# A change to a kernel

A Trainium2 kernel in Tile. Each change is traced through the code before it is run; then its result is given, and at the end why.

## The inputs

From the reference program:

~~~python
D_MODEL = 1024
BATCH = 1
SEQ = 256
DEPTH = 2
HEAD_DIM = 64
N_HEADS_TOTAL = D_MODEL // HEAD_DIM
N_HEADS_FOX = N_HEADS_TOTAL // 2
N_HEADS_SB = N_HEADS_TOTAL - N_HEADS_FOX
N_HEADS_SWA = N_HEADS_TOTAL
N_KV_SWA = max(1, N_HEADS_SWA // 8)
WINDOW = 128
Q_BLOCK = 128
ROPE_THETA = 500000.0
ROPE_DIM = HEAD_DIM // 4
D_FF = ((8 * D_MODEL // 3 + 127) // 128) * 128
N_EXPERTS = 8
TOP_K = 2
D_FF_EXPERT = 7 * D_MODEL // 2
D_PLE = 256
LN_EPS = 1e-5
N_EVEN = (DEPTH + 1) // 2
N_ODD = DEPTH // 2
DEEPNORM_ALPHA = (2.0 * DEPTH) ** 0.25
DEEPNORM_BETA = (8.0 * DEPTH) ** -0.25
FOX_W = N_HEADS_FOX * HEAD_DIM
SB_W = N_HEADS_SB * HEAD_DIM
AB_IN = 3 * FOX_W + N_HEADS_FOX + 3 * SB_W
AB_SPLITS = [FOX_W, 2 * FOX_W, 3 * FOX_W, 3 * FOX_W + N_HEADS_FOX,
             3 * FOX_W + N_HEADS_FOX + SB_W, 3 * FOX_W + N_HEADS_FOX + 2 * SB_W]
SWA_IN = (N_HEADS_SWA + 2 * N_KV_SWA) * HEAD_DIM
kernel_name = 'fox_stickbreak_swa_sink_moe_deepnorm_ple'
def setup_inputs(seed: int = 0) -> dict:
    key = jax.random.key(seed)
    ks = jax.random.split(key, 20)
    nrm = lambda k, shape, s: jax.random.normal(k, shape, F32) * s
    return {
        'x': nrm(ks[0], (BATCH, SEQ, D_MODEL), 1.0),
        'p': nrm(ks[1], (DEPTH, BATCH, SEQ, D_PLE), 1.0),
        'ln_mix_g': 1.0 + nrm(ks[2], (DEPTH, D_MODEL), 0.02),
        'ln_mix_b': nrm(ks[3], (DEPTH, D_MODEL), 0.02),
        'ln_ffn_g': 1.0 + nrm(ks[4], (DEPTH, D_MODEL), 0.02),
        'ln_ffn_b': nrm(ks[5], (DEPTH, D_MODEL), 0.02),
        'ab_w_in': nrm(ks[6], (N_EVEN, D_MODEL, AB_IN), D_MODEL ** -0.5),
        'ab_b_f': jax.random.uniform(ks[7], (N_EVEN, N_HEADS_FOX), F32, 1.0, 5.0),
        'ab_w_out': nrm(ks[8], (N_EVEN, FOX_W + SB_W, D_MODEL), (FOX_W + SB_W) ** -0.5 * DEEPNORM_BETA),
        'c_w_qkv': nrm(ks[9], (N_ODD, D_MODEL, SWA_IN), D_MODEL ** -0.5),
        'c_sinks': nrm(ks[10], (N_ODD, N_HEADS_SWA), 1.0),
        'c_w_out': nrm(ks[11], (N_ODD, N_HEADS_SWA * HEAD_DIM, D_MODEL), (N_HEADS_SWA * HEAD_DIM) ** -0.5 * DEEPNORM_BETA),
        'ffn_w_gate_up': nrm(ks[12], (N_EVEN, D_MODEL, 2 * D_FF), D_MODEL ** -0.5),
        'ffn_w_down': nrm(ks[13], (N_EVEN, D_FF, D_MODEL), D_FF ** -0.5 * DEEPNORM_BETA),
        'router_w': nrm(ks[14], (N_ODD, D_MODEL, N_EXPERTS), D_MODEL ** -0.5),
        'router_b': nrm(ks[15], (N_ODD, N_EXPERTS), 0.01),
        'moe_w_gate_up': nrm(ks[16], (N_ODD, N_EXPERTS, D_MODEL, 2 * D_FF_EXPERT), D_MODEL ** -0.5),
        'moe_w_down': nrm(ks[17], (N_ODD, N_EXPERTS, D_FF_EXPERT, D_MODEL), D_FF_EXPERT ** -0.5 * DEEPNORM_BETA),
        'ple_w_gate': nrm(ks[18], (DEPTH, D_MODEL, D_MODEL), D_MODEL ** -0.5),
        'ple_w_proj': nrm(ks[19], (DEPTH, D_PLE, D_MODEL), D_PLE ** -0.5 * 0.5),
    }
def setup_inputs(seed=0):
    import zlib
    import numpy as np
    out = dict(_drawn_inputs(seed))
    spreads = {}
    factors = {'c_sinks': 6.513, 'router_b': 7.297}
    for name, (base, spread) in spreads.items():
        noise = np.random.default_rng([zlib.crc32(name.encode()), seed]).standard_normal(out[name].shape)
        drawn = base * np.exp(spread * noise) if base else spread * noise
        out[name] = __import__('jax').numpy.asarray(drawn.astype(out[name].dtype))
    for name, factor in factors.items():
        out[name] = (out[name] * factor).astype(out[name].dtype)
    return out
~~~

## The kernel

This version passes the check below. Parts that the changes do not touch are left out, as marked.

~~~python
# ... lines 1 to 3 stand in the diff
import concourse.tile as tile
from concourse import mybir
from concourse._compat import with_exitstack
F32 = mybir.dt.float32
F32R = mybir.dt.float32r
BF16 = mybir.dt.bfloat16
I32 = mybir.dt.int32
AF = mybir.ActivationFunctionType
ALU = mybir.AluOpType
AX = mybir.AxisListType
P = 128
S = 256
D = 1024
NB = S // P
DFF = 2816
NE = 8
# ... lines 20 to 23 left out
EPS = 1e-5
# ... lines 25 to 28 left out
def shape_constants():
# ... lines 30 to 43 left out
    for b in range(NB):
        ang = ((b * P + i).astype(np.float32)[:, None] * inv[None, :]).astype(np.float32)
        co, si = np.cos(ang), np.sin(ang)
        c[:, C_ROPE + 32 * b:C_ROPE + 32 * (b + 1)] = np.concatenate([co, co, -si, si], axis=1)
    c[:, C_E8:C_E8 + 8] = (i % 32)[:, None] == np.arange(8)[None, :]
    e = np.arange(NE)
    c[0:8, C_RC:C_RC + 8] = np.eye(8)
    c[:, C_LT:C_LT + 64] = (e[None, :] < e[:, None]).reshape(-1)
    return c
@with_exitstack
def trunk(ctx: ExitStack, tc: tile.TileContext, cst, x, p, ln_mix_g, ln_mix_b, ln_ffn_g, ln_ffn_b, ab_w_in,
# ... lines 55 to 61 stand in the diff
    big = ctx.enter_context(pool("big"))
    rawp = ctx.enter_context(pool("rawp", reuse_waits="tile"))
    psA = ctx.enter_context(pool("psA", 4, space=bass.MemoryType.PSUM))
    psM = ctx.enter_context(pool("psM", 4, space=bass.MemoryType.PSUM))
    sm = ctx.enter_context(pool("sm"))
    HLW = 1024
    TMB = 1
    RB = 8
    TURNS = "2p3p4p5p6ppp107"
    LOOK, LOOKD = 2, 1
    KT = 3
# ... lines 73 to 81 stand in the diff
    def mis():
        return psM.tile([P, 512], F32, tag="mis", name="mis")
    def small(cols, name, bufs=2, dt=F32):
        return sm.tile([P, cols], dt, tag=name, name=name, bufs=bufs)
    def xtile():
        return big.tile([P, D], F32, tag="x", name="x", bufs=2)
    A.preload_act_table_set("natural_log_exp_and_others")
    c = cp.tile([P, C_ATT], F32, name="c")
    A.dma_start(c[:, :P], cst[:, :P])
    xs = [xtile() for _ in range(NB)]
    def load_x(b):
        for n in range(2):
            nc.sync.dma_start(xs[b][:, 512 * n:512 * (n + 1)], x[0, b * P:(b + 1) * P, 512 * n:512 * (n + 1)])
    w_first = [rawp.tile([P, 2048], F32, tag="raw", name="raw", bufs=7) for _ in range(2)]
# ... lines 96 to 99 left out
    load_first(0)
    nc.sync.dma_start(xs[0][:, 512:], x[0, 0:P, 512:])
    for k in range(1, 4):
        load_first(k)
    load_first(4, 4)
    ident = c[:, C_ID:C_ID + P]
    rw = cp.tile([P, 8, NE], F32, name="rw")
    identR = cp.tile([P, P], F32R, name="identR")
    triB = cp.tile([P, P], BF16, name="triB")
    onesB = cp.tile([P, P], BF16, name="onesB")
    V.memset(onesB, 1.0)
# ... lines 111 to 118 stand in the diff
        with after(afterL):
            return h, (eng or V).tensor_tensor(dstL, src, dstH, op=ALU.subtract)
    def rawtile(dt=F32):
        return rawp.tile([P, 2048], dt, tag="raw", name="raw", bufs=7)
    def gemm(hl, lhs, nk, w, col0, width, accs, seg=4, kh=2, korder=None, loaded=None, raws=None):
        segs = []
        k0 = 0
        while k0 < nk:
            n = min(4, nk - k0) if nk - k0 > seg else nk - k0
            segs.append((k0, n))
            k0 += n
        for k0, kn in segs:
            parts = {}
            for r0 in range(k0, k0 + kn, 4):
                rn = min(4, k0 + kn - r0)
                if raws:
                    raw = raws[r0 // 4]
                else:
                    raw = rawtile()
                    d0 = korder[r0] if korder else r0
                    nc.sync.dma_start(
                        raw[:, :rn * width].rearrange("p (k n) -> p k n", n=width),
                        w[d0 * P:(d0 + rn) * P, col0:col0 + width].rearrange("(k p) n -> p k n", p=P))
                step = 1 if raws and r0 == 0 else kh
                for s in range(0, rn, step):
                    m = min(step, rn - s)
                    H = hl.tile([P, HLW], F32R, tag="H", name="H")
                    L = hl.tile([P, HLW], F32R, tag="L", name="L")
                    split(H[:, :m * width], L[:, :m * width], raw[:, s * width:(s + m) * width])
                    for i in range(m):
                        parts[r0 + s + i] = (H[:, i * width:(i + 1) * width], L[:, i * width:(i + 1) * width])
            for b in range(NB):
# ... lines 151 to 153 left out
                for k in range(k0, k0 + kn):
                    H, L = parts[k]
                    for j, (a, W) in enumerate(((0, H), (0, L), (1, H))):
                        T.matmul(accs[b][:, :width], lhs(b, a, k), W,
                                 start=(k == 0 and j == 0), stop=(k == nk - 1 and j == 2))
    def gemm_full(hl, lhs, nk, w, seg=8, kh=2, korder=None):
        accs = [[None, None] for _ in range(NB)]
        for n in range(2):
            ac = [acc() for _ in range(NB)]
            gemm(hl, lhs, nk, w, 512 * n, 512, ac, seg, kh, korder)
            for b in range(NB):
                accs[b][n] = ac[b]
        return accs
    turned = [None]
    def tr4(src, n=4):
        ps = mis()
        for i in range(n):
            turned[0] = T.transpose(ps[:, i * P:(i + 1) * P], src[:, i * P:(i + 1) * P], ident)
        return ps
    def xTtile():
        return big.tile([P, 2, 8, P], F32R, tag="xT", name="xT", bufs=2)
    def tsplit(src, dst, n=8):
        for c0 in range(0, n, 4):
            m = min(4, n - c0)
            ps = tr4(src[:, c0 * P:(c0 + m) * P], m)
            pv = ps[:, :m * P].rearrange("p (k t) -> p k t", t=P)
            last = split(dst[:, 0, c0:c0 + m, :], dst[:, 1, c0:c0 + m, :], pv)
        return last
    def lhs_tok(tiles):
        return lambda b, a, k: tiles[b][:, a, k, :]
    def lnp(g_ap, b_ap):
        g = big.tile([P, D], F32, tag="lng", name="lng", bufs=1)
        bt = big.tile([P, D], F32, tag="lnb", name="lnb", bufs=1)
        nc.sync.dma_start(g, g_ap.broadcast_to([P, D]))
        nc.sync.dma_start(bt, b_ap.broadcast_to([P, D]))
        return g, bt
    def ln(z, o, g, bt, st=None):
        if st is None:
            st = small(12, "st")
            for n in range(2):
                V.bn_stats(st[:, 6 * n:6 * (n + 1)], z[:, 512 * n:512 * (n + 1)])
        mv = small(2, "mv")
        V.bn_aggr(mv, st)
        ve = small(1, "ve")
        V.tensor_scalar(ve, mv[:, 1:2], EPS, None, op0=ALU.add)
        rs = small(1, "rs")
        G.tensor_tensor(rs, ve, mhalf, op=ALU.pow)
        for n in range(2):
            sl = slice(512 * n, 512 * (n + 1))
            V.scalar_tensor_tensor(o[:, sl], z[:, sl], mv[:, 0:1], g[:, sl], op0=ALU.subtract, op1=ALU.mult)
            last = V.scalar_tensor_tensor(o[:, sl], o[:, sl], rs, bt[:, sl], op0=ALU.mult, op1=ALU.add)
        return last
    def resid_ln(b, xo, accs, g, bt):
        st = small(12, "st")
        for n in range(2):
            z = xo[:, 512 * n:512 * (n + 1)]
            V.scalar_tensor_tensor(z, z, ALPHA, accs[n], op0=ALU.mult, op1=ALU.add)
            V.bn_stats(st[:, 6 * n:6 * (n + 1)], z)
        ln(xo, xo, g, bt, st)
        return xo
    mhalf = cp.tile([P, 1], F32, name="mhalf")
    V.memset(mhalf, -0.5)
    def to_xT(tiles):
        r = []
        for b in range(NB):
            t = xTtile()
            tsplit(tiles[b], t)
            r.append(t)
        return r
    def p_prep(layer, hl, pt, pT, HL=None):
        for b in range(NB):
            nc.sync.dma_start(pt[b], p[layer, 0, b * P:(b + 1) * P, :])
            tsplit(pt[b], pT[b], 2)
        w = ple_w_proj[layer].rearrange("(k p) n -> p k n", p=P)
        raw = rawtile()
        nc.sync.dma_start(raw.rearrange("p (k n) -> p k n", n=D), w)
        if HL is None:
            HL = [[hl.tile([P, HLW], F32R, tag=tag, name=tag) for tag in "HL"] for k in range(2)]
        for k in range(2):
            split(*HL[k], raw[:, D * k:D * (k + 1)])
        return pT, HL
    def p_part(prep, b, n, ac):
        pT, HL = prep
        for k in range(2):
            for j, (a, w) in enumerate(((0, 0), (0, 1), (1, 0))):
                T.matmul(ac, pT[b][:, a, k, :], HL[k][w][:, 512 * n:512 * (n + 1)],
                         start=(k == 0 and j == 0), stop=(k == 1 and j == 2))
        return ac
    def p_proj(layer, hl, pt, pT):
        prep = p_prep(layer, hl, pt, pT)
        accs = [[None, None] for _ in range(NB)]
        for n in range(2):
            for b in range(NB):
                accs[b][n] = p_part(prep, b, n, acc())
# ... lines 248 to 252 left out
    def ple_out(b, xt, accs, pp, wp, dst, tag="sg"):
        for n in range(2):
            sl = slice(512 * n, 512 * (n + 1))
            sg = wp.tile([P, 512], F32, tag=tag, name="sg", bufs=2)
# ... lines 257 to 297 left out
    xT = [xTtile()]
# ... lines 299 to 311 left out
    with pool("hl0", 5, side="right") as hl, ExitStack() as es0:
# ... lines 313 to 364 left out
        def sb_b(t, r2):
            ws = []
            for ps, sp in r2:
                kw = dict(start=False, stop=True, skip_group_check=True)
# ... lines 369 to 376 left out
            po = r2[0][0]
# ... lines 378 to 395 left out
        def fox_b(t, r2):
            ws = [soft_b(ps, e, at) for ps, e in r2]
            po = r2[0][0]
# ... lines 399 to 424 left out
        A.activation(t1, t1, AF.Exp, scale=-1.0)
        A.activation(t1, t1, AF.Ln, bias=1.0)
        lf = at.tile([P, NB, 8], F32, name="lf")
        V.scalar_tensor_tensor(lf, fa, 0.0, t1, op0=ALU.min, op1=ALU.subtract)
        lfr = at.tile([P, NB, P], F32, tag="rh", name="lfr", bufs=2)
        G.memset(lfr, 0.0)
        for i, sg in enumerate((-1.0, -1.0, 1.0, 1.0)):
# ... lines 432 to 457 left out
        g, bt = lnp(ln_mix_g[0:1, :], ln_mix_b[0:1, :])
# ... lines 459 to 462 left out
        with pool("ff", 1, reuse_waits="tile") as ff:
            xT = to_xT(xs)
# ... lines 465 to 467 left out
            for f0 in range(0, DFF, 512):
# ... lines 469 to 473 left out
                hT = ff.tile([P, 2, 4, S], F32R, tag="hT", name="hT", bufs=6)
# ... lines 475 to 480 left out
            g, bt = lnp(ln_ffn_g[0:1, :], ln_ffn_b[0:1, :])
            accs = gemm_full(hl, lambda b, a, k: hTs[k // 4][:, a, k % 4, b * P:(b + 1) * P], DFF // P,
                             ffn_w_down[0])
            pt = ff.tile([P, NB, 256], F32, tag="hT", name="pt", bufs=6)
            pT = ff.tile([P, NB, 2, 2, P], F32R, tag="hT", name="pT", bufs=6)
            pacc = p_proj(0, hl, [pt[:, b] for b in range(NB)], [pT[:, b] for b in range(NB)])
            xs = [resid_ln(b, xs[b], accs[b], g, bt) for b in range(NB)]
        with pool("pl", 1, reuse_waits="tile") as pl:
            xT = to_xT(xs)
            pp = pl.tile([P, NB, D], F32, name="pp")
# ... lines 491 to 494 left out
        with pool("at1", 1, reuse_waits="tile") as at:
            xT = to_xT(xs)
# ... lines 497 to 542 left out
            def swa_b(t, r2):
                ws = [soft_b(ps, e, at) for ps, e in r2]
                po = r2[0][0]
# ... lines 546 to 562 left out
            g, bt = lnp(ln_mix_g[1:2, :], ln_mix_b[1:2, :])
# ... lines 564 to 566 left out
        moe = ctx.enter_context(pool("moe", 1, reuse_waits="tile"))
        pm_first = [moe.tile([P, 2, P], F32, tag="pm%d" % b, name="pm", bufs=2) for b in range(NB)]
    hl = ctx.enter_context(pool("hl1", HLB, side="right", reuse_waits="tile"))
    ring = ctx.enter_context(pool("ring", 1, side="right", reuse_waits="tile")) if RB else None
    turn = [0]
    def ringtile(dt=F32):
        i = TURNS[turn[0] % len(TURNS)]
        turn[0] += 1
        if i != "p":
            return ring.tile([P, 2048], dt, tag="raw" + i, name="raw", bufs=1)
        return rawtile(dt)
    [ring.tile([P, 2048], F32, tag="raw%d" % i, name="raw", bufs=1) for i in range(RB)]
    iota = c[:, C_IOTA:C_IOTA + P]
    lt = c[:, C_LT:C_LT + 64].rearrange("p (j i) -> p j i", i=NE)
    mask = cp.tile([P, NB, NE], F32, name="mask")
    maskB = cp.tile([P, NB, NE], BF16, name="maskB")
    order = cp.tile([P, NB, NE], F32, name="order")
    gate = cp.tile([P, NB, NE], F32, name="gate")
    rank = cp.tile([P, NB, NE], F32, name="rank")
# ... lines 586 to 588 left out
    first = [acc() for _ in range(2)]
    def place_first(b):
        return V.tensor_scalar(pm_first[b][:, 0, :], iota, rank[:, b, 0:1], mask[:, b, 0:1], op0=ALU.is_equal, op1=ALU.mult)
    def gather_first(b):
        for k in range(8):
            T.matmul(first[k // 4][:, (k % 4) * P:(k % 4 + 1) * P], xs[b][:, k * P:(k + 1) * P], pm_first[b][:, 0, :],
                     start=(b == 0 and k % 4 == 0), stop=(b == NB - 1), skip_group_check=True)
    made = [None]
    def wsplit(src, n, *after, eng=None):
        H = hl.tile([P, HLW], F32R, tag="H", name="H")[:, :n]
        L = hl.tile([P, HLW], F32R, tag="L", name="L")[:, :n]
        made[0] = split(H, L, src, *after, eng=eng)
        return H, L
    cols = [slice(FQ * q, min(FQ * (q + 1), FE)) for q in range(4)]
    chunks = [(c_.stop - c_.start) // P for c_ in cols]
    def fetch_(dst, src):
        with after(queued[0]):
            queued[0] = nc.sync.dma_start(dst, src)
    queued = [None]
    def load_gu(dst, e, q, k, s=slice(0, 2)):
# ... lines 609 to 611 left out
    for i, tag in AHEAD:
        if tag == "raw":
            t = ringtile()
        elif tag == "HL":
            t = [hl.tile([P, HLW], F32, tag=g, name="raw0") for g in "HL"]
        elif tag == "lng":
            t = [big.tile([P, D], F32, tag=g, name="raw0", bufs=1) for g in ("lng", "lnb")]
        elif tag == "xlo":
            t = [moe.tile([P, D], F32, tag="xlo", name="raw0", bufs=2) for g in range(2)]
        elif tag == "h":
            t = [moe.tile([P, FQ], F32, tag=g, name="raw0", bufs=1) for g in ("h", "ys")]
        else:
            t = moe.tile([P, 2048], F32, tag="hT", name="raw0", bufs=1)
# ... lines 625 to 631 left out
    def early(i, afterH, afterL):
        prepared[0, 0, i // 2, i % 2] = wsplit(ahead[0, i // 2][i % 2], FQ, afterH, afterL)
        return made[0]
    prepared = {}
    for b in range(NB):
        t = big.tile([P, 2, 8, P], F32, tag="xT", name="xTf", bufs=2)
        for k0 in range(0, 8, 4):
            ps = tr4(xs[b][:, k0 * P:(k0 + 4) * P])
            with after(h0 if b else None):
                A.copy(t[:, 0, k0:k0 + 4, :], ps.rearrange("p (k t) -> p k t", t=P))
        ps = mis()
        for k in range(8):
            q = T.matmul(ps[0:NE, 0:P], rw[:, k, :], t[:, 0, k, :], start=(k == 0), stop=(k == 7))
        turned_in.append(A.copy(lgT[0:NE, :], ps[0:NE, 0:P]))
        T.matmul(ps[:, P:P + NE], lgT, c[0:64, C_RC:C_RC + NE], start=True, stop=True)
        lps.append(ps)
        if b == 0:
            h0 = early(0, turned_in[0], None)[0]
    for b in range(NB):
        ps = lps[b]
        lg = small(NE, "lg")
        V.tensor_copy(lg, ps[:, P:P + NE])
        lgs.append(lg)
        li = lg[:, None, :].to_broadcast([P, NE, NE])
        lj = lg[:, :, None].to_broadcast([P, NE, NE])
        gt = small(128, "gt", 1).rearrange("p (j s i) -> p j s i", s=2, i=NE)
        V.tensor_tensor(gt[:, :, 1, :], li, lj, op=ALU.is_equal)
        V.tensor_tensor(gt[:, :, 0, :], li, lj, op=ALU.is_gt)
        V.tensor_tensor(gt[:, :, 1, :], gt[:, :, 1, :], lt, op=ALU.mult)
        V.tensor_reduce(order[:, b, :], gt.rearrange("p j s i -> p j (s i)"), axis=AX.X, op=ALU.add)
        V.tensor_scalar(maskB[:, b, :], order[:, b, :], 2.0, None, op0=ALU.is_lt)
        V.tensor_scalar(mask[:, b, :], order[:, b, :], 2.0, None, op0=ALU.is_lt)
        ps = mis()
        for a in range(b + 1):
            T.matmul(ps[:, 0:NE], triB if a == b else onesB, maskB[:, a, :], start=(a == 0), stop=(a == b))
        ranked = V.tensor_copy(rank[:, b, :], ps[:, 0:NE])
        placed.append(place_first(b))
        gather_first(b)
        if b:
            for i in range(1, EARLY):
                ready = early(i, turned_in[1], placed[1])
                if i < EARLYL:
                    readyL = ready[1]
    accx = xs
    @contextmanager
    def after_gather():
        with tc.issue_after(moved[0].ins), tc.issue_after(moved[1].ins):
            yield
    def keep_x():
        with after_gather():
            for b in range(NB):
                xHL.append((big.tile([P, D], F32R, tag="lng" if b == 0 else "lnb", name="xhi", bufs=1),
                            moe.tile([P, D], F32R, tag="xlo", name="xlo", bufs=2)))
                split(*xHL[b], xs[b])
                A.mul(xs[b], xs[b], ALPHA)
    def gates():
        with after_gather():
            ps = mis()
            for b in range(NB):
                T.matmul(ps[:, 0:NE], onesB, maskB[:, b, :], start=(b == 0), stop=(b == NB - 1))
            V.tensor_reduce(cnt, ps[:, 0:NE], axis=AX.X, op=ALU.max)
            V.tensor_copy(cnti, cnt)
            for b in range(NB):
                oh = small(2 * NE, "oh")
                for r in range(2):
                    V.tensor_scalar(oh[:, NE * r:NE * (r + 1)], order[:, b, :], float(r), None, op0=ALU.is_equal)
                pr = small(2 * NE, "pr")
                for r in range(2):
                    V.tensor_tensor(pr[:, NE * r:NE * (r + 1)], oh[:, NE * r:NE * (r + 1)], lgs[b], op=ALU.mult)
                m = small(2, "m")
                V.tensor_reduce(m, pr.rearrange("p (r e) -> p r e", e=NE), axis=AX.X, op=ALU.add)
                gg = small(2, "gg")
                V.tensor_tensor(gg[:, 0:1], m[:, 1:2], m[:, 0:1], op=ALU.subtract)
                A.activation(gg[:, 0:1], gg[:, 0:1], AF.Exp)
                V.tensor_scalar(gg[:, 1:2], gg[:, 0:1], 1.0, None, op0=ALU.add)
                V.reciprocal(gg[:, 1:2], gg[:, 1:2])
                V.tensor_tensor(gg[:, 0:1], gg[:, 0:1], gg[:, 1:2], op=ALU.mult)
# ... lines 709 to 715 stand in the diff
            for q in range(4):
                items += [(e, q, k, s) for k in range(8) for s in range(2 if q < 3 else 1)]
                if e or q:
                    items += [(e - (q == 0), (q - 1) % 4, k) for k in range(chunks[q - 1])]
        items += [(NE - 1, 3, k) for k in range(chunks[3])]
        used, passed = [0], [None]
# ... lines 722 to 729 stand in the diff
                    for i in range(0, 2, step):
                        fetch_(raw[:, D * i:D * (i + step)].rearrange("p (k n) -> p k n", n=D),
                               wd[:, 8 * q + k + i:8 * q + k + i + step, :])
                return wsplit(raws[0][:, D * (k % 2):D * (k % 2 + 1)], D)
            if q == 3:
                if k % 2 == 0:
                    raws[2] = t = ringtile()
                    for i in range(2):
                        load_gu(t[:, D * i:D * (i + 1)].rearrange("p (s n) -> p s n", s=2), e, q, k + i)
                return wsplit(raws[2][:, D * (k % 2):D * (k % 2 + 1)], D)
            if s == 0:
                raws[2] = ahead.pop((q, k), None) if slot0 == 0 and e == 0 else None
                if raws[2] is None:
                    t = ringtile()
                    load_gu(t.rearrange("p (s n) -> p s n", s=2), e, q, k)
                    raws[2] = [t[:, FQ * s:FQ * (s + 1)] for s in range(2)]
            hold = slot0 == 0 and e == 0 and q == 0 and k < 6
            with after_gather() if hold else nullcontext():
                return wsplit(raws[2][s], FQ)
        def emit(n):
            for it in items[used[0]:used[0] + n]:
                if it not in split_:
                    split_[it] = prepared.pop(it, None) or fetch(*it)
        def weights(*it):
# ... lines 754 to 756 left out
            return split_.pop(it)
        def places(e0, n, dt):
            pm = []
            for b in range(NB):
                t = moe.tile([P, 2, P], dt, tag="pm%d" % b, name="pm", bufs=2)[:, :n, :]
                for i in range(n):
                    rk = rank[:, b, e0 + i:e0 + i + 1]
                    if slot0:
                        rs = small(1, "rk")
                        V.tensor_scalar(rs, rk, -float(slot0), None, op0=ALU.add)
                        rk = rs
                    V.tensor_scalar(t[:, i, :], iota, rk, mask[:, b, e0 + i:e0 + i + 1], op0=ALU.is_equal, op1=ALU.mult)
                pm.append(t)
            return pm
        def gather1(e):
            pm = places(e, 1, F32) if e else pm_first
            xg = xTtile()
            for k0 in range(0, 8, 4):
                ps = mis() if e else first[k0 // 4]
                for k in range(4 if e else 0):
                    for b in range(NB):
                        T.matmul(ps[:, k * P:(k + 1) * P], xs[b][:, (k0 + k) * P:(k0 + k + 1) * P], pm[b][:, 0, :],
                                 start=(b == 0), stop=(b == NB - 1))
                moved = split(xg[:, 0, k0:k0 + 4, :], xg[:, 1, k0:k0 + 4, :], ps.rearrange("p (k t) -> p k t", t=P),
                              None if e else ready[0], None if e else readyL)
            st[e] = dict(xg=xg, pm=[t[:, 0, :] for t in pm])
            return moved
        def gather(e0):
            pm = places(e0, 2, F32R)
            xg = [xTtile(), xTtile()]
            for k in range(8):
                ps = mis()
                for a in range(2):
                    for b in range(NB):
                        T.matmul(ps[:, S * a:S * (a + 1)], xHL[b][a][:, k * P:(k + 1) * P],
                                 pm[b].rearrange("p e t -> p (e t)"), start=(b == 0), stop=(b == NB - 1))
                pv_ = ps.rearrange("p (a e t) -> p a e t", a=2, e=2)
                for i in range(2):
                    A.copy(xg[i][:, :, k, :], pv_[:, :, i, :])
            for i in range(2):
                st[e0 + i] = dict(xg=xg[i], pm=[t[:, i, :] for t in pm])
        def gate_up(e, q, hooks={}):
            xg = st[e]["xg"]
            nn = chunks[q] // 4
            ac = [acc() for _ in range(2 * nn)]
            for k in range(8):
                for s in range(nn):
                    H, L = weights(e, q, k, s)
                    for n in range(2):
                        sl = slice(512 * n, 512 * (n + 1))
                        for j, (a, W) in enumerate(((0, H), (0, L), (1, H))):
                            mm = T.matmul(ac[2 * s + n], xg[:, a, k, :], W[:, sl],
                                          start=(k == 0 and j == 0), stop=(k == 7 and j == 2))
                if k in hooks:
                    hooks[k](mm)
            emit(LOOK)
            h = moe.tile([P, FQ], F32, tag="h", name="h", bufs=1)
            with tc.issue_after(made[0][0].ins) if LOOK else nullcontext():
                for n in range(nn):
                    sl = slice(512 * n, 512 * (n + 1))
                    A.activation(h[:, sl], ac[n], AF.Silu)
                    V.tensor_tensor(h[:, sl], h[:, sl], ac[nn + n], op=ALU.mult)
            st[e]["h%d" % q] = h
        def trans(e, q):
            if e == NE - 1 and q == 3:
                hT = ringtile(F32R).rearrange("p (a k t) -> p a k t", a=2, k=8)
            else:
                hT = moe.tile([P, 2, 8, P], F32R, tag="hT", name="hT", bufs=1)
# ... lines 825 to 831 stand in the diff
            hT = st[e]["hT%d" % q]
            held = 2 if e == NE - 1 and q == 3 else 1
            for k0 in range(0, chunks[q], held):
                W_ = [weights(e, q, k) for k in range(k0, k0 + held)]
                for n in range(2):
                    sl = slice(512 * n, 512 * (n + 1))
                    for k in range(k0, k0 + held):
                        H, L = W_[k - k0]
# ... lines 840 to 847 stand in the diff
        def scatter(e):
            def turn_back(after, dt=F32R):
                pT = st[e]["pT"] = moe.tile([P, NB, P], dt, tag="pTe", name="pTe", bufs=1)
                ps = mis()
                with tc.issue_after(after.ins) if after else nullcontext():
                    for b in range(NB):
                        T.matmul(ps[:, b * P:(b + 1) * P], st[e]["pm"][b],
                                 ident if st[e]["pm"][b].dtype == F32 else identR, start=True, stop=True)
                A.copy(pT, ps[:, :S].rearrange("p (b t) -> p b t", b=NB))
            def half(n):
                def go(after):
                    ys = moe.tile([P, 2, 512], F32R, tag="ys", name="ys", bufs=1)
                    split(ys[:, 0], ys[:, 1], st[e]["y"][n])
                    for b in range(NB):
                        po = mis()
                        with tc.issue_after(after.ins):
                            for a in range(2):
                                T.matmul(po, st[e]["pT"][:, b, :], ys[:, a], start=(a == 0), stop=(a == 1))
# ... lines 866 to 888 stand in the diff
            gather(0)
        else:
            moved.extend(gather1(0))
        for e in range(NE):
            for q in range(4):
                gate_up(e, q, dict(zip(SC, scatter(e - 1))) if q == 1 and e else {})
                if slot0 == 0 and e == 0 and q == 0:
                    gates()
# ... lines 897 to 902 stand in the diff
                    down(e - 1, 3)
                if q == 3 and e % 2 and e + 1 < NE:
                    gather(e + 1)
# ... lines 906 to 1000 stand in the diff
        tail(P)
_INS = ['x', 'p', 'ln_mix_g', 'ln_mix_b', 'ln_ffn_g', 'ln_ffn_b', 'ab_w_in', 'ab_b_f', 'ab_w_out', 'c_w_qkv',
        'c_sinks', 'c_w_out', 'ffn_w_gate_up', 'ffn_w_down', 'router_w', 'router_b', 'moe_w_gate_up',
        'moe_w_down', 'ple_w_gate', 'ple_w_proj']
def kernel(**inputs):
    import concourse.bacc as bacc
    from concourse.bass_utils import run_bass_kernel_spmd
    nc = bacc.Bacc("TRN2", target_bir_lowering=False, num_devices=1, dynamic_dma_scratch_size=SCRATCH)
    arrays = {"in_cst": shape_constants()}
    for n in _INS:
        arrays["in_" + n] = np.ascontiguousarray(inputs[n])
    args = {n[3:]: nc.dram_tensor(n, a.shape, mybir.dt.from_np(a.dtype), kind="ExternalInput").ap()
            for n, a in arrays.items()}
    args["out"] = nc.dram_tensor("out", (1, S, D), F32, kind="ExternalOutput").ap()
    with tile.TileContext(nc) as tc:
        trunk(tc, **args)
    r = run_bass_kernel_spmd(nc, [arrays], core_ids=[0])
    return r.results[0]["out"]
~~~

## The check

Each version is built for the chip and then run in the instruction-level simulator with its race detector on. The run must end, and the outputs must be finite and agree with the reference within bounds. A version can fail by a data race, a semaphore race, a deadlock, NaN or inf, wrong values, a read of memory that it has not written, or a refusal by the build. The simulator fills memory that was never written with NaN and refuses most reads of bytes that still belong to an earlier tile. Tile gives a tile its slot at its first write; tiles of one tag take their slots in the order in which the code first writes them, while other ready work may be reordered; a deadlock over slots is found when the kernel is built.

## Change 1, to the kernel above

~~~diff
--- before.py
+++ after.py
@@ -1,3 +1,4 @@
+import functools
 import numpy as np
 from contextlib import ExitStack, contextmanager, nullcontext
 import concourse.bass as bass
@@ -55,7 +56,26 @@
           ab_b_f, ab_w_out, c_w_qkv, c_sinks, c_w_out, ffn_w_gate_up, ffn_w_down, router_w, router_b,
           moe_w_gate_up, moe_w_down, ple_w_gate, ple_w_proj, out):
     nc = tc.nc
-    V, A, T, G = nc.vector, nc.scalar, nc.tensor, nc.gpsimd
+    class Engine:
+        kept = False
+        def __init__(self, eng):
+            self.eng, self.last = eng, None
+        def __getattr__(self, name):
+            def issue(*args, **kw):
+                with after(self.last if Engine.kept else None):
+                    self.last = getattr(self.eng, name)(*args, **kw)
+                return self.last
+            return issue
+    @contextmanager
+    def in_order():
+        for eng in (V, A, T, G):
+            eng.last = None
+        Engine.kept = True
+        yield
+        Engine.kept = False
+    def after(ins):
+        return tc.issue_after(ins.ins) if ins else nullcontext()
+    V, A, T, G = (Engine(eng) for eng in (nc.vector, nc.scalar, nc.tensor, nc.gpsimd))
     def pool(name, bufs=1, **kw):
         return tc.tile_pool(name=name, bufs=bufs, **kw)
     cp = ctx.enter_context(pool("cp"))
@@ -73,9 +93,7 @@
     SC = (0, 2, 5)
     HLB = 4
     EARLY, EARLYL = 2, 2
-    TBP, TB0, TB1, TB2 = (8,), (8,), (8,), (8,)
-    NLAST = 2
-    POOLW = {(0, 0, 0): (1, 0), (0, 0, 2): (1, 0), (0, 4, 0): (0, 0), (0, 4, 2): (0, 0), (1, 0, 0): (1, 0), (1, 0, 2): (1, 0), (1, 4, 0): (1, 0), (1, 4, 2): (0, 0)}
+    NLAST = (256, 256)
     AHEAD = ((0, "raw"), (1, "raw"), (2, "raw"), (3, "raw"), (4, "raw"), (5, "raw"), (6, "raw"), (9, "raw"), (10, "raw"), (11, "raw"), (12, "raw"), (13, "raw"), (7, "hT"), (8, "h"), (14, "lng"), (15, "xlo"))
     def acc():
         return psA.tile([P, 512], F32, tag="acc", name="acc")
@@ -111,8 +129,6 @@
     lgT = cp.tile([64, P], F32, name="lgT")
     V.memset(lgT, 0.0)
     V.memset(lgT[32:33, :], 1.0)
-    def after(ins):
-        return tc.issue_after(ins.ins) if ins else nullcontext()
     def split(dstH, dstL, src, afterH=None, afterL=None, eng=None):
         with after(afterH):
             h = A.copy(dstH, src)
@@ -709,7 +725,7 @@
                 V.tensor_scalar(gate[:, b, :], oh[:, 0:NE], gg[:, 1:2], None, op0=ALU.mult)
                 V.scalar_tensor_tensor(gate[:, b, :], oh[:, NE:2 * NE], gg[:, 0:1], gate[:, b, :],
                                        op0=ALU.mult, op1=ALU.add)
-    def experts(slot0, begin, finish):
+    def experts(slot0, finish):
         st = {}
         items, raws, split_ = [], {}, {}
         for e in range(NE):
@@ -722,8 +738,6 @@
         def fetch(e, q, k, s=None):
             if s is None:
                 if k % 2 == 0:
-                    if e == NE - 1 and q == 3:
-                        begin(k)
                     raws[0] = raw = ringtile()
                     wd = moe_w_down[0, e].rearrange("(k p) n -> p k n", p=P)
                     step = 1 if e == NE - 1 and q == 3 and k == 2 else 2
@@ -825,7 +839,7 @@
             with tc.issue_after(passed[0].ins) if passed[0] else nullcontext():
                 tsplit(st[e]["h%d" % q], hT, chunks[q])
             st[e]["hT%d" % q] = hT
-        def down(e, q, lastmm=None):
+        def down(e, q):
             if q == 0:
                 st[e]["y"] = [mis(), mis()]
             y = st[e]["y"]
@@ -840,8 +854,6 @@
                         for j, (a, W) in enumerate(((0, H), (0, L), (1, H))):
                             mm = T.matmul(y[n], hT[:, a, k, :], W[:, sl], start=(q == 0 and k == 0 and j == 0),
                                           stop=(q == 3 and k == chunks[3] - 1 and j == 2))
-                            if lastmm is not None:
-                                lastmm.append(mm)
                 if k == min(KT, chunks[q] - 1):
                     passed[0] = mm
             emit(LOOKD)
@@ -866,23 +878,9 @@
                         add(e, b, n, po)
                 return go
             return turn_back, half(0), half(1)
-        def scatter_end(e):
-            ys = moe.tile([P, 2, 512], F32, tag="ys", name="ys", bufs=1)
-            stats = [small(12, "st") for b in range(NB)]
-            done = None
-            for n in range(2):
-                (A.copy if n == 0 else V.tensor_copy)(ys[:, n], st[e]["y"][n])
-                for b in range(NB):
-                    po = acc()
-                    T.matmul(po, st[e]["pT"][:, b, :], ys[:, n], start=True, stop=True)
-                    with after(done if n and b else None):
-                        add(e, b, n, po)
-                        V.bn_stats(stats[b][:, 6 * n:6 * (n + 1)], accx[b][:, 512 * n:512 * (n + 1)])
-                    if n:
-                        done = finish(b, stats[b], done)
         def add(e, b, n, po):
             sl = slice(512 * n, 512 * (n + 1))
-            V.scalar_tensor_tensor(accx[b][:, sl], po, gate[:, b, e:e + 1], accx[b][:, sl],
+            return V.scalar_tensor_tensor(accx[b][:, sl], po, gate[:, b, e:e + 1], accx[b][:, sl],
                                    op0=ALU.mult, op1=ALU.add)
         if slot0:
             queued[0] = None
@@ -897,6 +895,8 @@
                 if slot0 == 0 and e == 0 and q == 1:
                     gather1(1)
                     keep_x()
+                if slot0 == 0 and e == 1 and q == 0:
+                    turn_p()
                 if q:
                     down(e, q - 1)
                 elif e:
@@ -906,95 +906,172 @@
                 trans(e, q)
         scatter(NE - 1)[0](None, F32)
         down(NE - 1, 3)
-        begin(8)
-        scatter_end(NE - 1)
+        finish(st[NE - 1]["y"], st[NE - 1]["pT"], functools.partial(add, NE - 1))
+    pT1 = moe.tile([P, NB, 2, 2, P], F32R, name="pT1")
+    def turn_p():
+        pt = moe.tile([P, NB, 256], F32, tag="ys", name="pt", bufs=1)
+        nc.sync.dma_start(pt, p[1, 0].rearrange("(b p) n -> p b n", p=P))
+        for b in range(NB):
+            tsplit(pt[:, b], pT1[:, b], 2)
     def tail(slot0):
-        x2, xT, gb, wraw, sgs, prep, pp = [], [], [], [], [], [], []
-        w = ple_w_gate[1].rearrange("(k p) n -> p k n", p=P)
-        def load_w(n, k0):
-            raw = ringtile()
-            nc.sync.dma_start(raw.rearrange("p (k n) -> p k n", n=512), w[:, k0:k0 + 4, 512 * n:512 * (n + 1)])
-            wraw.append(raw)
-        def begin(i):
-            if i in TBP:
-                pt = ringtile()
-                prep.append(pt[:, :512].rearrange("p (b n) -> p b n", b=NB))
-                nc.sync.dma_start(prep[0], p[1, 0].rearrange("(b p) n -> p b n", p=P))
-                pw = ringtile()
-                nc.sync.dma_start(pw.rearrange("p (k n) -> p k n", n=D), ple_w_proj[1].rearrange("(k p) n -> p k n", p=P))
-                pT = moe.tile([P, NB, 2, 2, P], F32R, tag="h", name="pT", bufs=1)
+        HL, sgs = [[], []], []
+        def finish(y, pT, add):
+            pw, gb = ringtile(), ringtile()
+            nc.sync.dma_start(pw.rearrange("p (k n) -> p k n", n=D), ple_w_proj[1].rearrange("(k p) n -> p k n", p=P))
+            nc.sync.dma_start(gb[:, :D], ln_ffn_g[1:2, :].broadcast_to([P, D]))
+            nc.sync.dma_start(gb[:, D:], ln_ffn_b[1:2, :].broadcast_to([P, D]))
+            g, bt = gb[:, :D], gb[:, D:]
+            w = ple_w_gate[1].rearrange("(k p) n -> p k n", p=P)
+            raws = []
+            for n in range(2):
+                for k0 in (0, 4):
+                    raws.append(ringtile())
+                    nc.sync.dma_start(raws[-1].rearrange("p (k n) -> p k n", n=512),
+                                      w[:, k0:k0 + 4, 512 * n:512 * (n + 1)])
+            pp = ringtile().rearrange("p (b n) -> p b n", b=NB)
+            x2t = moe.tile([P, NB, D], F32, tag="hT", name="x2", bufs=1)
+            x2 = [x2t[:, b, :] for b in range(NB)]
+            xT = [xTtile() for b in range(NB)]
+            ys = moe.tile([P, 2, 512], F32, tag="ys", name="ys", bufs=1)
+            stats, mv, ve, rs = ([small(m, name) for b in range(NB)] for m, name in ((12, "st"), (2, "mv"), (1, "ve"), (1, "rs")))
+            pHL = [[hl.tile([P, HLW], F32R, tag=tag, name=tag) for tag in "HL"] for k in range(2)]
+            half = [slice(0, 512), slice(512, D)]
+            pos, pps, tps = {}, {}, {}
+            def place(b, n):
+                pos[b, n] = acc()
+                T.matmul(pos[b, n], pT[:, b, :], ys[:, n], start=True, stop=True)
+            def take(b, n):
+                add(b, n, pos[b, n])
+                V.bn_stats(stats[b][:, 6 * n:6 * (n + 1)], accx[b][:, half[n]])
+            def spread(b):
+                V.bn_aggr(mv[b], stats[b])
+                V.tensor_scalar(ve[b], mv[b][:, 1:2], EPS, None, op0=ALU.add)
+                G.tensor_tensor(rs[b], ve[b], mhalf, op=ALU.pow)
+            def norm1(b, n):
+                V.scalar_tensor_tensor(x2[b][:, half[n]], accx[b][:, half[n]], mv[b][:, 0:1], g[:, half[n]],
+                                       op0=ALU.subtract, op1=ALU.mult)
+            def norm2(b, n):
+                V.scalar_tensor_tensor(x2[b][:, half[n]], x2[b][:, half[n]], rs[b], bt[:, half[n]],
+                                       op0=ALU.mult, op1=ALU.add)
+            def project(b, n):
+                pps[b, n] = p_part(([pT1[:, i] for i in range(NB)], pHL), b, n, mis())
+            def keep_p(b, n):
+                A.copy(pp[:, b, half[n]], pps[b, n])
+            def turn(b, n):
+                tps[b, n] = tr4(x2[b][:, half[n]]).rearrange("p (k t) -> p k t", t=P)
+            def x_high(b, n):
+                A.copy(xT[b][:, 0, 4 * n:4 * n + 4, :], tps[b, n])
+            def x_low(b, n):
+                V.tensor_tensor(xT[b][:, 1, 4 * n:4 * n + 4, :], tps[b, n], xT[b][:, 0, 4 * n:4 * n + 4, :],
+                                op=ALU.subtract)
+            def pw_low(k, n):
+                G.tensor_tensor(pHL[k][1][:, half[n]], pw[:, D * k:D * (k + 1)][:, half[n]], pHL[k][0][:, half[n]],
+                                op=ALU.subtract)
+            def w_src(i):
+                return raws[i // 2][:, D * (i % 2):D * (i % 2 + 1)]
+            def w_high(i):
+                if i < 2:
+                    H, L = (hl.tile([P, HLW], F32R, tag=tag, name=tag) for tag in "HL")
+                else:
+                    t = ringtile(F32R)
+                    H, L = t[:, :D], t[:, D:]
+                w_hl.append((H, L))
+                HL[i // 4].extend((H[:, half[j]], L[:, half[j]]) for j in range(2))
+                A.copy(H, w_src(i))
+            def w_low(i, eng):
+                eng.tensor_tensor(w_hl[i][1], w_src(i), w_hl[i][0], op=ALU.subtract)
+            w_hl = []
+            def product(ac, b, n, sl, ks):
+                for a, v in ((0, 0), (1, 0), (0, 1)):
+                    for k in ks:
+                        T.matmul(ac[:, sl], xT[b][:, a, k, :], HL[n][k][v][:, sl],
+                                 start=(k == 0 and a == v), stop=(k == 7 and v == 1))
+            def gate(b, n, c0, m, between=None):
+                sl = slice(c0, c0 + m)
+                ac = acc()
+                product(ac, b, n, sl, range(4))
+                if between:
+                    between()
+                product(ac, b, n, sl, range(4, 8))
+                o = slice(512 * n + sl.start, 512 * n + sl.stop)
+                sg = moe.tile([P, 512], F32, tag=("h", "ys")[len(sgs) % 2], name="sg", bufs=1)[:, sl]
+                sgs.append(sg)
+                return sg, ac[:, sl], b, o
+            def ple(sg, ac, b, o):
+                A.activation(sg, ac, AF.Sigmoid)
+                V.tensor_tensor(sg, sg, pp[:, b, o], op=ALU.mult)
+                V.tensor_tensor(x2[b][:, o], x2[b][:, o], sg, op=ALU.add)
+                nc.sync.dma_start(out[0, b * P:(b + 1) * P, o], x2[b][:, o])
+            with in_order():
+                A.copy(ys[:, 0], y[0])
+                A.copy(pHL[0][0], pw[:, :D])
+                G.tensor_copy(pHL[1][0], pw[:, D:])
+                A.copy(ys[:, 1], y[1])
+                pw_low(0, 0)
+                pw_low(1, 0)
                 for b in range(NB):
-                    tsplit(prep[0][:, b], pT[:, b], 2)
-                prep[:] = [[pT[:, b] for b in range(NB)],
-                           [wsplit(pw[:, D * k:D * (k + 1)], D, eng=G) for k in range(2)]]
-            if i in TB0:
-                gb.append(ringtile())
-                nc.sync.dma_start(gb[0][:, :D], ln_ffn_g[1:2, :].broadcast_to([P, D]))
-                nc.sync.dma_start(gb[0][:, D:], ln_ffn_b[1:2, :].broadcast_to([P, D]))
-            if i in TB1:
-                load_w(0, 0)
-            if i in TB2:
-                load_w(0, 4)
-        def project(b):
-            if not pp:
-                pp.append(ringtile().rearrange("p (b n) -> p b n", b=NB))
-            for n in range(2):
-                A.copy(pp[0][:, b, 512 * n:512 * (n + 1)], p_part(prep, b, n, mis()))
-        def finish(b, stats, before):
-            if b == 0:
-                x2t = moe.tile([P, NB, D], F32, tag="hT", name="x2", bufs=1)
-                x2.extend([x2t[:, 0, :], x2t[:, 1, :]])
-            g, bt = gb[0].rearrange("p (k n) -> p k n", k=2)[:, 0, :], gb[0][:, D:]
-            with after(before):
-                normed = ln(accx[b], x2[b], g, bt, stats)
-            if b == 0:
-                project(0)
-            xT.append(xTtile())
-            h, l = tsplit(x2[b], xT[b])
-            if b == 0:
-                project(1)
-                split_x.append((h, l))
-            return normed
-        split_x = []
-        experts(slot0, begin, finish)
-        HL = []
-        for n in range(2):
-            HL.append([])
-            for k0 in range(0, 8, 4):
-                if n:
-                    load_w(n, k0)
-                raw = wraw.pop(0)
-                for k in range(0, 4, 2):
-                    eng, a = POOLW[n, k0, k]
-                    if n:
-                        t = ringtile(F32R)
-                        H, L = t[:, :D], t[:, D:]
-                        with after(split_x[0][0]):
-                            h = A.copy(H, raw[:, 512 * k:512 * (k + 2)])
-                        l = (G if eng else V).tensor_tensor(L, raw[:, 512 * k:512 * (k + 2)], H, op=ALU.subtract)
-                    else:
-                        H, L = wsplit(raw[:, 512 * k:512 * (k + 2)], D, None if eng else split_x[0][0],
-                                      None if eng else split_x[0][1], eng=G if eng else None)
-                    HL[n] += [(H[:, 512 * i:512 * (i + 1)], L[:, 512 * i:512 * (i + 1)]) for i in range(2)]
-        for b in range(NB):
-            for n in range(2):
-                m = NLAST if n and b else 1
-                for c0 in range(m):
-                    sl = slice(512 // m * c0, 512 // m * (c0 + 1))
-                    ac = acc()
-                    runs = ((0, 0), (0, 1), (1, 0))
-                    order_ = [(k, r) for k in range(8) for r in runs]
-                    if b == 0:
-                        order_ = [(k, r) for h in range(0, 8, 4) for r in (runs[0], runs[2], runs[1]) for k in range(h, h + 4)]
-                    for i, (k, (a, v)) in enumerate(order_):
-                        T.matmul(ac[:, sl], xT[b][:, a, k, :], HL[n][k][v][:, sl], start=(i == 0), stop=(i == 23))
-                    o = slice(512 * n + sl.start, 512 * n + sl.stop)
-                    sg = moe.tile([P, 512], F32, tag=("h", "ys")[len(sgs) % 2], name="sg", bufs=1)[:, sl]
-                    sgs.append(sg)
-                    A.activation(sg, ac[:, sl], AF.Sigmoid)
-                    V.tensor_tensor(sg, sg, pp[0][:, b, o], op=ALU.mult)
-                    V.tensor_tensor(x2[b][:, o], x2[b][:, o], sg, op=ALU.add)
-                    nc.sync.dma_start(out[0, b * P:(b + 1) * P, o], x2[b][:, o])
+                    for n in range(2):
+                        place(b, n)
+                pw_low(0, 1)
+                for n in range(2):
+                    take(0, n)
+                spread(0)
+                pw_low(1, 1)
+                for b in range(NB):
+                    project(b, 0)
+                    keep_p(b, 0)
+                for n in range(2):
+                    norm1(0, n)
+                for n in range(2):
+                    norm2(0, n)
+                w_high(0)
+                w_high(1)
+                w_low(0, G)
+                w_low(1, G)
+                project(0, 1)
+                for n in range(2):
+                    turn(0, n)
+                    x_high(0, n)
+                keep_p(0, 1)
+                project(1, 1)
+                take(1, 0)
+                for n in range(2):
+                    x_low(0, n)
+                w_high(2)
+                w_high(3)
+                keep_p(1, 1)
+                w_low(2, V)
+                w_low(3, V)
+                late = [gate(0, 0, 0, 512)]
+                take(1, 1)
+                spread(1)
+                w_high(4)
+                w_high(5)
+                w_low(4, G)
+                for n in range(2):
+                    norm1(1, n)
+                for n in range(2):
+                    norm2(1, n)
+                w_low(5, G)
+                w_high(6)
+                w_high(7)
+                def ready():
+                    for n in range(2):
+                        turn(1, n)
+                        x_high(1, n)
+                    for n in range(2):
+                        x_low(1, n)
+                    w_low(6, G)
+                    w_low(7, V)
+                late.append(gate(0, 1, 0, 512, ready))
+                for t in late:
+                    ple(*t)
+                ple(*gate(1, 0, 0, 512))
+                c0 = 0
+                for m in NLAST:
+                    ple(*gate(1, 1, c0, m))
+                    c0 += m
+        experts(slot0, finish)
     tail(0)
     top = nc.values_load(cnti[0:1, 0:1], min_val=0, max_val=S)
     with tc.If(top > P):
~~~

### Trace

1. The diff, in order.
   - It imports `functools`.
   - `Engine` wraps V, A, T and G. `in_order()` chains each engine's instructions, and `after` moves up.
   - TBP, TB0 to TB2 and POOLW go; `NLAST = (256, 256)`.
   - `experts(slot0, finish)` drops `begin`, `down` drops `lastmm`, and `add` returns its instruction.
   - `scatter_end` goes; `turn_p()` is called at e=1, q=0, slot0=0.
   - `pT1` is a new moe tile of [P,2,2,2,128] F32R, 4096 bytes. `pt` takes tag "ys".
   - `tail` is rewritten. It uses ring tiles, hl H/L, moe "hT", "h" and "ys", psA "acc", psM "mis" and big "xT".

2. Wrapper. `__getattr__` fires only for missing names, and `eng`, `last` and `kept` exist. `(eng or V)` is true for a plain object. `after` is bound before the first engine call. With `kept` False the context is null. `in_order()` clears every `last`, so the block in `tail(P)` takes no edge from outside its If. Each chain runs in code order on one engine, so only a slot or data need pointing against code order could close a cycle. Steps 4 to 7 test that.

3. Who writes `pT1`? `tsplit(pt[:, b], pT1[:, b], 2)` has m=2, and `dst[:, 0, 0:2, :]` and `dst[:, 1, 0:2, :]` cover all of [P,2,2,P]. `p_part` reads `pT[b][:, a, k, :]` with a,k in 0..1. The call runs in the slot0=0 pass and the tile is unique under its name, so `tail(P)` reads the same bytes. `pt` sits in "ys" (bufs 1): the prefetched raw0 there is used up in expert 0, and `scatter(0)` asks for "ys" only at `gate_up(1, 1)`. At e=1, q=0 y of expert 0 holds two of four mis slots, leaving two for the transposes. Closed.

4. Are the 13 ring tiles of `finish` distinct? TURNS has 15 entries: seven p and 2,3,4,5,6,1,0,7. That matches rawp's 7 buffers and ring's 8. Tiles 0 to 6 are pw, gb, four raws and pp; tiles 7 to 12 come from `w_high(2..7)`. Thirteen consecutive turns never repeat a buffer. Tile 12 falls on the buffer of turn -3, a late expert-7 tile. Down weights of (7,3) take two tiles and `trans` takes one for hT, all older and drained by earlier code. Among p tiles, pp is first written by `keep_p(0,0)`, before `w_high(2)`, as the `tile()` order has it. No reversal.

5. hl has four H and four L. `down(7,3)` leaves four pairs, (7,3,0..3). `pHL` takes two pairs and `w_high(0)`, `w_high(1)` two more. Each waits for down matmuls that come before `place` on T. First writes of H are pHL0 (A), pHL1 (G), w0, w1; of L, pw_low(0,0), pw_low(1,0), w_low 0, w_low 1. Later products use ring tiles, so no fifth pair is asked for.

6. mis, four slots: y0 and y1 are released by the two A copies into ys. Then p00, p10, p01, t00, t01, p11, t10, t11.
   - t01 needs p00's slot: `keep_p(0,0)` stands earlier on A and needs project(0,0).
   - p11 takes the slot of p10, also kept earlier.
   - t10 and t11 need p01 and t00. `keep_p(0,1)` and `x_low(0,0)` both precede `ready`.
   - A waits at `keep_p(1,1)` for T's project(1,1), which stands before gate(0,0) on T.

   Every wait points backward.

7. acc, four slots: four `place` results fill them. gate(0,0) needs `take(0,0)` and gate(0,1) needs `take(0,1)`, both earlier on V. gate(1,0) takes that of `take(1,0)`; the first half of gate(1,1) that of `take(1,1)`. The last half needs gate(0,0)'s, freed by the first `ple`, emitted before it. sg alternates h, ys, h, ys, h: the third comes after the first `ple`. `ys` is last read by `place`, before the first sigmoid. Nothing cyclic.

8. Does the interrupted group in gate(0,1) lose sums? `product` opens with start only at k=0 and a==v, which among (0,0), (1,0), (0,1) is (0,0) alone. The second call covers ks 4..7 with no start and stops at k=7, v=1. The transposes in `ready` go to mis banks. The Trainium skill's PSUM page says a first_mm matmul clears bits only in its own bank and quadrants, so ac keeps its bits. The two 256-column parts have separate acc tiles.

9. Indices of the gate weights. `raws` are (n0,k0), (n0,k4), (n1,k0), (n1,k4). `w_src(i)` takes half of `raws[i // 2]`, two k rows of 512. `HL[i // 4]` gains two per i, so k runs 0..7. At gate(0,0), w 0..3 have high and low parts. gate(0,1)'s first part needs w 4 and 5, both issued. w 6 and 7 get their lows in `ready`, before ks 4..7. `xT[0]` is whole before gate(0,0) and `xT[1]` before gate(1,0).

10. LN and output. stats, mv, ve and rs take two tiles each of bufs 2. `take(1,0)` writes stats[1] half 0, `take(1,1)` half 1, then `spread(1)`. norm1 and norm2 cover both halves for both b. The tile `gate` used by `add` is trunk's; the local `gate` function lives in `finish` only. `partial(add, 7)` receives (b, n, po). out columns 0..512, 512..768 and 768..1024 are covered for b=1, and both 512 halves for b=0.

11. Operand legality. G touches pw, pHL, w raws with their H and L tiles, ve, mhalf and rs, all SBUF. This matters because the Trainium skill's PSUM page bars GpSimd from PSUM. `x_low` has one PSUM input. `G.tensor_copy` into F32R is new; G already wrote F32R in the old subtract.

12. Space. In KiB: ring 64, rawp 56, hl 32, big 32 (x 8, xT 16, lng/lnb 8), moe 29 (xlo 8, hT 8, h 4, ys 4, pm 4, pTe 1), then 4 for pT1. That is 217 KiB = 222208 bytes of 229376, leaving 7168 for cp, sm and scratch. sm is about 1.8 KiB and the printed cp tiles near 2 KiB besides `c`. C_ATT and SCRATCH are left out, so the total cannot be closed. The margin is small but not shown negative.

13. Weighing. No cycle, stale read or missing term was found. The riskiest new access is project reading `pT1`, closed by `turn_p` writing every element in the first pass. The residual risk is the 4096 bytes of `pT1` meeting the unseen SCRATCH and constants. The forecast is that the version passes, with a refusal for space the main alternative.

Verdict before the run: it passes the check (chance of passing: 77 in 100).

### Result

The version passed the check.

## Why change 1 passed

A near version read memory that it had not written, or went out of bounds:

~~~text
RuntimeError: Attempt to read data for sbuf tensor raw_12760 (id: 2490) accessed memory that's potentially conflicting with
  - raw_12520 (line 592, id: 2441)
~~~

From that version to this one:

~~~diff
--- before.py
+++ after.py
@@ -982,11 +982,16 @@
                 eng.tensor_tensor(w_hl[i][1], w_src(i), w_hl[i][0], op=ALU.subtract)
             w_hl = []
-            def gate(b, n, c0, m, by):
+            def product(ac, b, n, sl, ks):
+                for a, v in ((0, 0), (1, 0), (0, 1)):
+                    for k in ks:
+                        T.matmul(ac[:, sl], xT[b][:, a, k, :], HL[n][k][v][:, sl],
+                                 start=(k == 0 and a == v), stop=(k == 7 and v == 1))
+            def gate(b, n, c0, m, between=None):
                 sl = slice(c0, c0 + m)
                 ac = acc()
-                runs = ((0, 0), (1, 0), (0, 1))
-                order_ = [(k, r) for h in range(0, 8, by) for r in runs for k in range(h, h + by)]
-                for i, (k, (a, v)) in enumerate(order_):
-                    T.matmul(ac[:, sl], xT[b][:, a, k, :], HL[n][k][v][:, sl], start=(i == 0), stop=(i == 23))
+                product(ac, b, n, sl, range(4))
+                if between:
+                    between()
+                product(ac, b, n, sl, range(4, 8))
                 o = slice(512 * n + sl.start, 512 * n + sl.stop)
                 sg = moe.tile([P, 512], F32, tag=("h", "ys")[len(sgs) % 2], name="sg", bufs=1)[:, sl]
@@ -1038,5 +1043,5 @@
                 w_low(2, V)
                 w_low(3, V)
-                late = [gate(0, 0, 0, 512, 4)]
+                late = [gate(0, 0, 0, 512)]
                 take(1, 1)
                 spread(1)
@@ -1051,18 +1056,19 @@
                 w_high(6)
                 w_high(7)
-                late.append(gate(0, 1, 0, 512, 4))
-                for n in range(2):
-                    turn(1, n)
-                    x_high(1, n)
-                for n in range(2):
-                    x_low(1, n)
-                w_low(6, G)
-                w_low(7, V)
+                def ready():
+                    for n in range(2):
+                        turn(1, n)
+                        x_high(1, n)
+                    for n in range(2):
+                        x_low(1, n)
+                    w_low(6, G)
+                    w_low(7, V)
+                late.append(gate(0, 1, 0, 512, ready))
                 for t in late:
                     ple(*t)
-                ple(*gate(1, 0, 0, 512, 8))
+                ple(*gate(1, 0, 0, 512))
                 c0 = 0
                 for m in NLAST:
-                    ple(*gate(1, 1, c0, m, 8))
+                    ple(*gate(1, 1, c0, m))
                     c0 += m
         experts(slot0, finish)
~~~

The easiest place to break is `gate(0, 1, 0, 512, ready)`. `w_high(6)` and `w_high(7)` each take a ring tile and fill only its first half by `A.copy(H, w_src(i))`. The second half, `L = t[:, D:]`, is written by `w_low(6, G)` and `w_low(7, V)`.

`HL[i // 4].extend(...)` makes these rows k = 4, 5 and k = 6, 7 of `HL[1]`. `product(ac, b, n, sl, range(4))` therefore reads only tiles 4 and 5, whose low halves are already written. Then `between()` runs `ready`, and only after it does `product(ac, b, n, sl, range(4, 8))` read the last two low halves.

The near version issued all 24 matmuls of `gate(0, 1, 0, 512, 4)` before `w_low(6, G)` and `w_low(7, V)`. Dependencies are taken from code order, so the four of them that read the low halves of tiles 6 and 7 (k = 4 to 7 with v = 1) had no writer of `L` to wait for. The bytes still belonged to the tile that held the slot before.

The message says this: a read of `raw_12760` meets `raw_12520`. It does not name the matmul or the half, but the low half of tile 6 is likely, as the first read in that order. The deciding rule, that most reads of bytes that still belong to an earlier tile are refused, comes from the check's text, and the message shows this read refused.

On a chip. No chip run of this version is shown, and a pass in the simulator leaves that open.

The trace in hindsight. The forecast was right. Step 9 decided it: w 6 and 7 "get their lows in `ready`, before ks 4..7". Recounted, `w_high(6)` gives k = 4, 5 and `w_high(7)` gives k = 6, 7, so the step holds. Step 8 closes the other side of the split: one start, one stop, transposes in other banks.

Step 13 names `pT1` as the riskiest access; the near version failed on the low halves of step 9 instead.

Step 12 rested on the left-out C_ATT and SCRATCH; its 217 KiB recounts, and the pass settles that the space fits. Steps 3 and 4 lean on left-out lines of the expert prefetch; the pass settles them for this build.

To carry over. When a tile is filled in two parts by separate helpers and matmuls are moved between them, list for each k which helper writes the high and the low half, and check that both stand in the code before the first product over that k.
